# A change to a kernel

A Trainium2 kernel in Tile. Each change is traced through the code before it is run; then its result is given, and at the end why.

## The inputs

From the reference program:

~~~python
D_MODEL = 1024
BATCH = 1
SEQ = 256
DEPTH = 1
PLE_DIM = 256
MIX_WIDTH = D_MODEL
GDN_WIDTH = MIX_WIDTH // 2
HGRN_WIDTH = MIX_WIDTH - GDN_WIDTH
HEAD_DIM = 128
GDN_HEADS = GDN_WIDTH // HEAD_DIM
HGRN_HEADS = HGRN_WIDTH // HEAD_DIM
CONV_WIDTH = 4
GDN_CHUNK = 64
HGRN_CHUNK = 16
D_FF = 4 * D_MODEL
EPS = 1e-6
OFF_GDN_QKV = 0
OFF_GDN_Z = OFF_GDN_QKV + 3 * GDN_WIDTH
OFF_GDN_A = OFF_GDN_Z + GDN_WIDTH
OFF_GDN_B = OFF_GDN_A + GDN_HEADS
OFF_HG_F = OFF_GDN_B + GDN_HEADS
OFF_HG_I = OFF_HG_F + HGRN_WIDTH
OFF_HG_Q = OFF_HG_I + HGRN_WIDTH
OFF_HG_G = OFF_HG_Q + HGRN_WIDTH
IN_COLS = OFF_HG_G + HGRN_WIDTH
N_META = 16
D_MIX = D_MODEL
D_SC = D_MIX // 2
D_CF = D_MIX - D_SC
N_GROUPS_SC = 8
N_GROUPS_CF = 8
SC_WIDTH = 3
CF_WIDTH = 31
D_IN = 3 * D_SC + 2 * D_CF
PEER_HEADS = 8
PEER_N_KEYS = 128
PEER_N_EXPERTS = PEER_N_KEYS * PEER_N_KEYS
PEER_D_KEY = 256
PEER_D_HALF = PEER_D_KEY // 2
PEER_TOPK = 16
PEER_CHUNK = 256
_drawn_inputs = setup_inputs
def setup_inputs(seed=0):
    out = dict(first_inputs(seed))
    for name, value in second_inputs(seed + 1).items():
        if name != "x":
            out[name + "_2"] = value
    return out
def setup_inputs(seed=0):
    import zlib
    import numpy as np
    out = dict(_drawn_inputs(seed))
    spreads = {}
    factors = {'gdn_a_log': 3.465,
     'gdn_dt_bias': 7.044,
     'gdn_norm': 3.982,
     'hgrn_norm': 3.323,
     'post_mix_norm': 2.894,
     'pre_mlp_norm': 3.158,
     'post_mlp_norm': 9.367,
     'ple_norm': 17.365,
     'norm_mix_g_2': 3.244,
     'cf_conv_b_2': 10.276,
     'cf_ln_g_2': 26.144,
     'cf_ln_b_2': 25.012,
     'out_norm_g_sc_2': 29.18,
     'out_norm_g_cf_2': 25.795,
     'norm_ffn_g_2': 19.804,
     'final_norm_g_2': 8.018}
    for name, (base, spread) in spreads.items():
        noise = np.random.default_rng([zlib.crc32(name.encode()), seed]).standard_normal(out[name].shape)
        drawn = base * np.exp(spread * noise) if base else spread * noise
        out[name] = __import__('jax').numpy.asarray(drawn.astype(out[name].dtype))
    for name, factor in factors.items():
        out[name] = (out[name] * factor).astype(out[name].dtype)
    return out
~~~

## The kernel

This version passes the check below. Parts that the changes do not touch are left out, as marked.

~~~python
from contextlib import ExitStack
import concourse.bass as bass
import concourse.tile as tile
from concourse import mybir
from concourse._compat import with_exitstack
import concourse._compat as _compat
def _warn_once_fixed(msg, *args, **kwargs):
    pass
_compat.warn_once_per_call_stack = _warn_once_fixed
_compat.log.warn_once_per_call_stack = _warn_once_fixed
FT = mybir.dt.float32
BF = mybir.dt.bfloat16
# ... lines 13 to 15 left out
OP = mybir.AluOpType
AX = mybir.AxisListType
P = 128
T = 256
D = 1024
KT = D // P
EPS = 1e-6
NEG = -3.0e38
N_META = 16
TM = T + N_META
DBG = None
@with_exitstack
def body(ctx: ExitStack, tc: tile.TileContext, A, out):
    nc = tc.nc
    V, S, G, PE = nc.vector, nc.scalar, nc.gpsimd, nc.tensor
    def dbg(name, t, view=lambda o: o):
        if DBG is not None and name in DBG:
            nc.sync.dma_start(view(DBG[name]), t)
# ... lines 34 to 44 stand in the diff
    for c in range(2):
# ... lines 46 to 57 stand in the diff
    upper = consts.tile([P, P], FT, name="upper")
# ... lines 59 to 65 left out
    gnorm = consts.tile([P, P], FT, name="gnorm")
    hnorm = consts.tile([P, P], FT, name="hnorm")
    at = {}
    with ExitStack() as st:
        tp_ = st.enter_context(pool("init"))
        ji = tp_.tile([P, P], I32, name="ji")
        G.iota(ji, pattern=[[1, P]], base=0, channel_multiplier=-1)
        V.tensor_scalar(ident, ji, 0.0, None, op0=OP.is_equal)
        rowsrc = [("pre_mix_norm", 8), ("pre_mlp_norm", 8), ("norm_mix_g_2", 8), ("norm_ffn_g_2", 8),
# ... lines 75 to 80 left out
        for name, n in rowsrc:
            a = A[name]
            nc.scalar.dma_start(rows[0][r:r + n, :], bass.AP(tensor=a.tensor, offset=a.offset, ap=[[P, n], [1, P]]))
            at[name] = (0, r)
            r += n
        a = A["cf_conv_w_2"]
        nc.scalar.dma_start(rows[1][:124, :], bass.AP(tensor=a.tensor, offset=a.offset, ap=[[P, 124], [1, P]]))
        at["cf_conv_w_2"] = (1, 0)
        nc.scalar.dma_start(adt[:, 0:4], bc(A["gdn_a_log"], 4))
        nc.scalar.dma_start(adt[:, 4:8], bc(A["gdn_dt_bias"], 4))
# ... lines 91 to 97 stand in the diff
        V.tensor_scalar(negm, upper, 1.0, 1.0e30, op0=OP.subtract, op1=OP.mult)
        strict = tp_.tile([P, P], FT, name="strict")
        V.tensor_scalar(strict, ji, 0.0, None, op0=OP.is_gt)
        ii = tp_.tile([P, P], I32, name="ii")
        jj = tp_.tile([P, P], I32, name="jj")
        G.iota(ii, pattern=[[1, P]], base=0, channel_multiplier=0)
        G.iota(jj, pattern=[[0, P]], base=0, channel_multiplier=1)
        xj = tp_.tile([P, P], I32, name="xj")
        V.tensor_tensor(xj, ii, jj, op=OP.bitwise_xor)
        xf = tp_.tile([P, P], FT, name="xf")
        V.tensor_tensor(xf, xj, strict, op=OP.mult)
# ... lines 109 to 114 left out
        G.iota(iota16, pattern=[[1, 16]], base=0, channel_multiplier=0, allow_small_or_imprecise_dtypes=True)
    def col(name, i, n=1):
        b, r0 = at[name]
# ... lines 118 to 144 stand in the diff
            if g is None:
                S.copy(d, pt[:, :m, :np_])
# ... lines 147 to 182 stand in the diff
    uhalo = carry.tile([P, 4, 30], FT, name="uhalo")
    xhalo = carry.tile([P, 4, 2], FT, name="xhalo")
    ea = carry.tile([P, 4], FT, name="ea")
    lb = carry.tile([P, 4], FT, name="lb")
# ... lines 187 to 196 stand in the diff
            def conv(blk, ps):
# ... lines 198 to 202 left out
                S.copy(q[:, 3:], ps)
# ... lines 204 to 206 left out
                V.tensor_scalar(y, q[:, 0:P], col("gdn_conv", blk), None, op0=OP.mult)
                for k in range(1, 4):
                    V.scalar_tensor_tensor(y, q[:, k:k + P], col("gdn_conv", k * 12 + blk), y,
# ... lines 210 to 222 stand in the diff
                    S.activation(z[:, :260], ps[:, :260], AF.Silu)
                else:
# ... lines 225 to 241 stand in the diff
        S.activation(beta, a["ab"][:, 4:8], AF.Sigmoid)
# ... lines 243 to 246 left out
        S.activation(u, u, AF.Exp, scale=-1.0)
        S.activation(u, u, AF.Ln, bias=1.0)
        V.scalar_tensor_tensor(u, t, 0.0, u, op0=OP.max, op1=OP.add)
        gdec = mp.tile([P, 4], FT, name="gdec")
# ... lines 251 to 267 stand in the diff
            else:
                xn = mp.tile([P, 4, P], FT, name="vb")
                V.tensor_tensor(xn, pt, head4(beta), op=OP.mult)
            nat.append(xn)
# ... lines 272 to 288 stand in the diff
        S.copy(gs, gcR)
        kbT = m2.tile([P, 4, P], FT, name="kbT", tag="t4")
        V.tensor_tensor(kbT, bR, knT, op=OP.mult)
        gd = m2.tile([P, 4, P], FT, name="gd", tag="t4")
        V.tensor_tensor(gd, gs, over4(ident), op=OP.mult)
        gc = mp.tile([P, 4], FT, name="gc")
        V.tensor_reduce(gc, gd, axis=AX.X, op=OP.add)
        dt = mp.tile([P, 4, P], FT, name="dt")
# ... lines 297 to 308 stand in the diff
        V.tensor_tensor(qkd, qk, dt, op=OP.mult)
        X = m2.tile([P, 4, P], FT, name="X", tag="X")
# ... lines 311 to 317 stand in the diff
        S.copy(Tm, pt)
# ... lines 319 to 350 stand in the diff
            kt = mp.tile([P, 4], FT, name="kt")
# ... lines 352 to 358 stand in the diff
        else:
            eg = mp.tile([P, 4], FT, name="eg")
# ... lines 361 to 372 stand in the diff
            S.copy(vn, pu)
# ... lines 374 to 386 stand in the diff
            V.tensor_sub(lb, lgt, lgt)
# ... lines 388 to 392 left out
            V.tensor_scalar(olb, lb, -1.0, 1.0, op0=OP.mult, op1=OP.add)
        kT = mp.tile([P, 4, P], FT, name="kT")
# ... lines 395 to 401 stand in the diff
        S.activation(X_, X_, AF.Exp, scale=-1.0)
        S.activation(X_, X_, AF.Ln, bias=1.0)
        V.scalar_tensor_tensor(ca, fT, 0.0, X_, op0=OP.min, op1=OP.subtract)
        K_ = fT
        V.tensor_scalar(K_, fT, -1.0, 80.0, op0=OP.mult, op1=OP.min)
        S.activation(K_, K_, AF.Exp)
        V.tensor_tensor(K_, K_, head4(lb), op=OP.mult)
        S.activation(X_, K_, AF.Ln, bias=1.0)
# ... lines 410 to 416 stand in the diff
        for l in range(7):
# ... lines 418 to 422 left out
            cL, cR = halves(cc)
            xL, xR = halves(X_)
            S.activation(xL, cL, AF.Exp)
# ... lines 426 to 455 stand in the diff
                PE.matmul(po[:, b, :], Q_[:, b, :], S1h[:, b, :], start=False, stop=True)
        V.tensor_copy(o, po)
# ... lines 458 to 539 stand in the diff
        with ExitStack() as mx:
            mp = mx.enter_context(pool("cv"))
            m2 = mx.enter_context(pool("cv2", 2))
            x2 = mp.tile([P, KT, W], FT, name="x2")
# ... lines 544 to 551 stand in the diff
                V.memset(uc[:, :, :14], 0.0)
# ... lines 553 to 559 stand in the diff
                V.tensor_scalar(cf[:, b, :], uc[:, b, 0:P], col("cf_conv_w_2", b), col("cf_conv_b_2", b),
                                op0=OP.mult, op1=OP.add)
# ... lines 562 to 571 stand in the diff
                else:
# ... lines 573 to 579 stand in the diff
            sc = mp.tile([P, 4, P], FT, name="sc")
            def conv3(b, ps):
                V.tensor_scalar(sc[:, b, :], xv[:, b, 0:P], col("sc_conv_w_2", b), None, op0=OP.mult)
                for k in range(1, 3):
# ... lines 584 to 592 stand in the diff
                V.tensor_scalar(o, ps[:, :P], scale, bias, op0=OP.mult, op1=OP.add)
                return o
            def part_rstd(src):
                sq = mp.tile([P, 4, P], FT, name="sqc")
                V.tensor_mul(sq, src, src)
                ms = part_sum(sq, 1.0 / 512, EPS)
                S.activation(ms, ms, AF.Sqrt)
# ... lines 600 to 606 stand in the diff
            V.tensor_tensor(cf, cf, over4(rs), op=OP.mult)
            for b in range(4):
                S.activation(cf[:, b, :], cf[:, b, :], AF.Silu, scale=col("cf_ln_g_2", b), bias=col("cf_ln_b_2", b))
            for i, (src, gn) in enumerate(((sc, "out_norm_g_sc_2"), (cf, "out_norm_g_cf_2"))):
                rs = part_rstd(src)
                V.tensor_tensor(src, src, over4(rs), op=OP.mult)
# ... lines 613 to 651 stand in the diff
                S.copy(sc, ps[:, :2 * P].rearrange("p (s n) -> p s n", s=2))
# ... lines 653 to 663 left out
                V.tensor_tensor(cand, v16[:, 0, :][:, :, None].to_broadcast([P, 16, 16]),
                                v16[:, 1, :][:, None, :].to_broadcast([P, 16, 16]), op=OP.add)
# ... lines 666 to 675 left out
                for s in range(2):
# ... lines 677 to 690 left out
                    V.tensor_reduce(es, eq, axis=AX.X, op=OP.add)
# ... lines 692 to 755 stand in the diff
        "cf_conv_w_2", "cf_conv_b_2", "cf_ln_g_2", "cf_ln_b_2", "out_norm_g_sc_2", "out_norm_g_cf_2", "w_out_2",
        "norm_ffn_g_2", "peer_w_q_2", "peer_sub_keys_2", "peer_u_2", "peer_v_2", "final_norm_g_2"]
def kernel(**inputs):
# ... lines 759 to 763 left out
    for name in _INS:
        a = np.ascontiguousarray(inputs[name])
        arrays[f"in_{name}_dram"] = a
        args[name] = nc.dram_tensor(f"in_{name}_dram", a.shape, mybir.dt.from_np(a.dtype), kind="ExternalInput").ap()
    out = nc.dram_tensor("out_0_dram", (1, T, D), FT, kind="ExternalOutput").ap()
# ... lines 769 to 772 left out
~~~

## The check

Each version is built for the chip and then run in the instruction-level simulator with its race detector on. The run must end, and the outputs must be finite and agree with the reference within bounds. A version can fail by a data race, a semaphore race, a deadlock, NaN or inf, wrong values, a read of memory that it has not written, or a refusal by the build. The simulator fills memory that was never written with NaN and refuses most reads of bytes that still belong to an earlier tile. Tile gives a tile its slot at its first write; tiles of one tag take their slots in the order in which the code first writes them, while other ready work may be reordered; a deadlock over slots is found when the kernel is built.

## Change 1, to the kernel above

~~~diff
--- before.py
+++ after.py
@@ -34,11 +34,19 @@
     def pool(name, bufs=1, side="left"):
         return tc.tile_pool(name=name, bufs=bufs, side=side, reuse_waits="tile")
     consts = ctx.enter_context(pool("consts"))
-    small = ctx.enter_context(pool("small", 2))
     resid = ctx.enter_context(pool("resid"))
-    pmm = ctx.enter_context(tc.tile_pool(name="pmm", bufs=4, space=bass.MemoryType.PSUM))
-    ptp = ctx.enter_context(tc.tile_pool(name="ptp", bufs=2, space=bass.MemoryType.PSUM))
-    pva = ctx.enter_context(tc.tile_pool(name="pva", bufs=1, space=bass.MemoryType.PSUM))
+    def psum(name, bufs, cx=ctx):
+        return cx.enter_context(tc.tile_pool(name=name, bufs=bufs, space=bass.MemoryType.PSUM))
+    class Stream:
+        def __init__(self, name, pmm, ptp=None, small=None, scratch=None, ring=None, xp=None):
+            self.pmm, self.ptp, self.small, self.scratch, self.ring, self.xp = pmm, ptp, small, scratch, ring, xp
+            self.name = name
+        def mm(self, shape=(P, 512)):
+            return self.pmm.tile(list(shape), FT, name="mm" + self.name, tag="mm")
+        def tp(self):
+            if self.ptp is None:
+                return self.mm((P, 4, P))
+            return self.ptp.tile([P, 4, P], FT, name="tp" + self.name, tag="tp")
     def bc(ap, n):
         return bass.AP(tensor=ap.tensor, offset=ap.offset, ap=[[0, P], [1, n]])
     h = []
@@ -46,12 +54,14 @@
         t = resid.tile([P, D], FT, name=f"h{c}")
         nc.sync.dma_start(t, A["x"][0, c * P:(c + 1) * P, :])
         h.append(t)
-    w2p = ctx.enter_context(pool("w2", 4, "right"))
+    w2p = ctx.enter_context(pool("w2", 3, "right"))
     w1ctx = ctx.enter_context(ExitStack())
-    w1p = w1ctx.enter_context(pool("w1", 5, "right"))
-    wring = [w1p, w2p]
-    def load_w(c, w, c0, n, kt=KT, k0=0):
-        t = wring[c].tile([P, kt, n], FT, name="w", tag="w")
+    w1p = w1ctx.enter_context(pool("w1", 3, "right"))
+    p0mm, p0tp, p1mm = psum("p0mm", 2), psum("p0tp", 1), psum("p1mm", 2)
+    mixps = ctx.enter_context(ExitStack())
+    pg, ph = psum("pg", 2, mixps), psum("ph", 1, mixps)
+    def load_w(Z, w, c0, n, kt=KT, k0=0):
+        t = Z.ring.tile([P, kt, n], FT, name="w", tag="w")
         nc.sync.dma_start(t, w.rearrange("(k p) n -> p k n", p=P)[:, k0:k0 + kt, c0:c0 + n])
         return t
     ident = consts.tile([P, P], FT, name="ident")
@@ -91,7 +101,7 @@
         nc.scalar.dma_start(gnorm, bc(A["gdn_norm"], P))
         nc.scalar.dma_start(hnorm, bc(A["hgrn_norm"], P))
         for i in range(2):
-            pt = ptp.tile([P, P], FT, name="ptc", tag="tp")
+            pt = p0tp.tile([P, 4, P], FT, name="ptc", tag="tp")[:, 0, :]
             PE.transpose(pt, rows[i], ident)
             V.tensor_copy(cols[i], pt)
         V.tensor_scalar(upper, ji, 0.0, None, op0=OP.is_ge)
@@ -118,27 +128,39 @@
         return cols[b][:, r0 + i:r0 + i + n]
     pr = ctx.enter_context(pool("peer"))
     carry = ctx.enter_context(pool("carry"))
-    xpool = ctx.enter_context(pool("xT", 2))
-    aout = ctx.enter_context(pool("aout", 2))
+    st = []
+    for c in range(2):
+        st.append(Stream(str(c), (p0mm, p1mm)[c], (p0tp, None)[c],
+                         small=ctx.enter_context(pool(f"small{c}", 2)),
+                         scratch=ctx.enter_context(pool(f"scratch{c}", 2 - c)),
+                         ring=(w1p, w2p)[c], xp=ctx.enter_context(pool(f"xT{c}", 2 - c))))
+    ain = ctx.enter_context(pool("ain", 2))
+    aout1 = ctx.enter_context(pool("aout1"))
+    mixctx = ctx.enter_context(ExitStack())
+    Zg = Stream("g", pg, small=mixctx.enter_context(pool("smallg", 2)))
+    Zh = Stream("h", ph, small=mixctx.enter_context(pool("smallh", 2)))
+    mixp, mix2 = mixctx.enter_context(pool("mp")), mixctx.enter_context(pool("m2", 2))
+    a0ctx = ctx.enter_context(ExitStack())
+    aouts = [a0ctx.enter_context(pool("aout0")), aout1]
     def gain(pl, name, tag, n=D):
-        t = pl.tile([P, n], FT, name=tag)
+        t = pl.tile([P, n], FT, name="gain", tag=tag)
         nc.sync.dma_start(t, bc(A[name], n))
         return t
-    def rsqrt_of(ss, n, scale, np_=P):
-        t = small.tile([P, n], FT, name="rs", tag=f"rs{n}")
+    def rsqrt_of(Z, ss, n, scale, np_=P):
+        t = Z.small.tile([P, n], FT, name="rs", tag=f"rs{n}")
         G.tensor_scalar(t[:np_], ss[:np_], scale, EPS, op0=OP.mult, op1=OP.add)
-        r_ = small.tile([P, n], FT, name="rr", tag=f"rr{n}")
+        r_ = Z.small.tile([P, n], FT, name="rr", tag=f"rr{n}")
         G.tensor_tensor(r_[:np_], t[:np_], mhalf[:np_, :n], op=OP.pow)
         return r_
-    def row_rstd(x, pl, n=D, np_=P):
-        jk = pl.tile([P, n], FT, name="jk", tag="jk", bufs=1)
-        ss = small.tile([P, 1], FT, name="ss", tag="ss")
+    def row_rstd(Z, x, n=D, np_=P):
+        jk = Z.scratch.tile([P, n], FT, name="jk", tag="jk")
+        ss = Z.small.tile([P, 1], FT, name="ss", tag="ss")
         S.activation(jk[:np_], x, AF.Square, accum_out=ss[:np_])
-        return rsqrt_of(ss, 1, 1.0 / n, np_)
-    def transpose_in(dst, x, n, g=None, np_=P, c0=0):
+        return rsqrt_of(Z, ss, 1, 1.0 / n, np_)
+    def transpose_in(Z, dst, x, n, g=None, np_=P, c0=0):
         for k0 in range(0, n, 4):
             m = min(4, n - k0)
-            pt = ptp.tile([P, 4, P], FT, name="pt", tag="tp")
+            pt = Z.tp()
             for k in range(m):
                 PE.transpose(pt[:, k, :np_], x[:np_, (k0 + k) * P:(k0 + k + 1) * P], ident[:np_, :np_])
             d = dst[:, k0:k0 + m, c0:c0 + np_]
@@ -147,36 +169,34 @@
             else:
                 V.tensor_tensor(d, pt[:, :m, :np_],
                                 g[:, k0:k0 + m][:, :, None].to_broadcast([P, m, np_]), op=OP.mult)
-    def norm_T(dst, x, pl, gname, np_=P, c0=0):
-        r_ = row_rstd(x[:np_], pl, np_=np_)
-        xs = pl.tile([P, D], FT, name="xs", tag="jk", bufs=1)
+    def norm_T(Z, dst, x, gname, np_=P, c0=0):
+        r_ = row_rstd(Z, x[:np_], np_=np_)
+        xs = Z.scratch.tile([P, D], FT, name="xs", tag="jk")
         V.tensor_scalar(xs[:np_], x[:np_], r_[:np_], None, op0=OP.mult)
-        transpose_in(dst, xs, KT, g=col(gname, 0, 8), np_=np_, c0=c0)
-    def nat512(c, xT, w, c0):
-        ps = pmm.tile([P, 512], FT, name="ps", tag="mm")
+        transpose_in(Z, dst, xs, KT, g=col(gname, 0, 8), np_=np_, c0=c0)
+    def nat512(Z, xT, w, c0):
+        ps = Z.mm()
         for kh in range(2):
-            wt = load_w(c, w, c0, 512, kt=4, k0=kh * 4)
+            wt = load_w(Z, w, c0, 512, kt=4, k0=kh * 4)
             for k in range(4):
                 PE.matmul(ps, xT[:, kh * 4 + k, :], wt[:, k, :], start=kh + k == 0, stop=kh * 4 + k == 7)
         return ps
-    def trans_blocks(c, xT, w, c0, nb, n, evac):
+    def trans_blocks(Z, xT, w, c0, nb, n, evac):
         for b0 in range(0, nb, 2):
-            wt = load_w(c, w, c0 + b0 * P, 2 * P)
+            wt = load_w(Z, w, c0 + b0 * P, 2 * P)
             for b in range(2):
-                ps = pmm.tile([P, 512], FT, name="ps", tag="mm")
+                ps = Z.mm()
                 for k in range(KT):
                     PE.matmul(ps[:, :n], wt[:, k, b * P:(b + 1) * P], xT[:, k, :n], start=k == 0, stop=k == KT - 1)
                 evac(b0 + b, ps[:, :n])
-    def post_norm_add(y, c, pl, gt):
-        r_ = row_rstd(y, pl)
+    def post_norm_add(Z, y, c, gt):
+        r_ = row_rstd(Z, y)
         V.scalar_tensor_tensor(y, y, r_, gt, op0=OP.mult, op1=OP.mult)
         V.tensor_add(h[c], h[c], y)
     def head4(ap):
         return ap[:, :, None].to_broadcast([P, 4, P])
     def over4(ap):
         return ap[:, None, :].to_broadcast([P, 4, P])
-    def psum4(name):
-        return pmm.tile([P, 4, P], FT, name=name, tag="mm")
     S1 = carry.tile([P, 4, P], FT, name="S1")
     S1h = carry.tile([P, 4, P], FT, name="S1h")
     halo = carry.tile([P, 12, 3], FT, name="halo")
@@ -187,10 +207,11 @@
     olb = carry.tile([P, 4], FT, name="olb")
     def stage_in(c):
         o = {}
-        with ExitStack() as mx:
-            m2 = mx.enter_context(pool("ain", 2))
-            xT = xpool.tile([P, KT, P], FT, name="xT", tag="xT")
-            norm_T(xT, h[c], m2, "pre_mix_norm")
+        Z = st[c]
+        if True:
+            m2, aout = ain, aouts[c]
+            xT = Z.xp.tile([P, KT, P], FT, name="xT", tag="xT")
+            norm_T(Z, xT, h[c], "pre_mix_norm")
             w_in = A["w_in"][0]
             cv = aout.tile([P, 3, 4, P], FT, name="cv")
             cur = {}
@@ -210,13 +231,13 @@
                                            op0=OP.mult, op1=OP.add)
                 if blk % 4 == 3:
                     S.activation(cv[:, blk // 4], cv[:, blk // 4], AF.Silu)
-            trans_blocks(c, xT, w_in, 0, 12, P, conv)
+            trans_blocks(Z, xT, w_in, 0, 12, P, conv)
             o["cv"] = cv
             z = aout.tile([P, 512], FT, name="z")
             ab = aout.tile([P, 8], FT, name="ab")
             for i in (1, 0):
-                wt = load_w(c, w_in, 1536 + 260 * i, 260)
-                ps = pmm.tile([P, 512], FT, name="ps", tag="mm")
+                wt = load_w(Z, w_in, 1536 + 260 * i, 260)
+                ps = Z.mm()
                 for k in range(KT):
                     PE.matmul(ps[:, :260], xT[:, k, :], wt[:, k, :], start=k == 0, stop=k == KT - 1)
                 if i == 0:
@@ -225,17 +246,18 @@
                     V.tensor_copy(ab, ps[:, 252:260])
                     S.activation(z[:, 260:], ps[:, :252], AF.Silu)
             fT = aout.tile([P, 4, P], FT, name="fT")
-            trans_blocks(c, xT, w_in, 2056, 4, P, lambda b, ps: V.tensor_copy(fT[:, b, :], ps))
+            trans_blocks(Z, xT, w_in, 2056, 4, P, lambda b, ps: V.tensor_copy(fT[:, b, :], ps))
             qT = aout.tile([P, 4, P], FT, name="qT")
-            trans_blocks(c, xT, w_in, 3080, 4, P, lambda b, ps: S.activation(qT[:, b, :], ps, AF.Silu))
+            trans_blocks(Z, xT, w_in, 3080, 4, P, lambda b, ps: S.activation(qT[:, b, :], ps, AF.Silu))
             iN = aout.tile([P, 512], FT, name="iN")
-            V.tensor_copy(iN, nat512(c, xT, w_in, 2568))
+            V.tensor_copy(iN, nat512(Z, xT, w_in, 2568))
             gN = aout.tile([P, 512], FT, name="gN")
-            S.activation(gN, nat512(c, xT, w_in, 3592), AF.Silu)
+            S.activation(gN, nat512(Z, xT, w_in, 3592), AF.Silu)
             o.update(z=z, ab=ab, fT=fT, qT=qT, iN=iN, gN=gN)
         return o
     def gdn(c, a, mp, m2):
         cv = a["cv"]
+        Z = Zg
         if c == 0:
             S.activation(ea, adt[:, 0:4], AF.Exp)
         beta = mp.tile([P, 4], FT, name="beta")
@@ -251,17 +273,17 @@
         V.scalar_tensor_tensor(gdec, u, -1.0, ea, op0=OP.mult, op1=OP.mult)
         nat = []
         for s in range(3):
-            pt = ptp.tile([P, 4, P], FT, name="pt", tag="tp")
+            pt = Z.tp()
             for b in range(4):
                 PE.transpose(pt[:, b, :], cv[:, s, b, :], ident)
             if s < 2:
-                xn = mp.tile([P, 4, P], FT, name=f"nat{s}")
+                xn = mp.tile([P, 4, P], FT, name=f"nat{s}", tag=f"nat{s}")
                 S.copy(xn, pt)
                 sq = m2.tile([P, 4, P], FT, name="sq", tag="t4")
                 V.tensor_mul(sq, xn, xn)
-                ss = small.tile([P, 4], FT, name="ss4")
+                ss = Z.small.tile([P, 4], FT, name="ss4")
                 V.tensor_reduce(ss, sq, axis=AX.X, op=OP.add)
-                rr = rsqrt_of(ss, 4, 1.0)
+                rr = rsqrt_of(Z, ss, 4, 1.0)
                 if s == 0:
                     V.tensor_scalar(rr, rr, float(P) ** -0.5, None, op0=OP.mult)
                 V.tensor_tensor(xn, xn, head4(rr), op=OP.mult)
@@ -272,17 +294,17 @@
         qn, kn, vb = nat
         qkT = []
         for s in range(2):
-            pt = ptp.tile([P, 4, P], FT, name="pt", tag="tp")
+            pt = Z.tp()
             for b in range(4):
                 PE.transpose(pt[:, b, :], nat[s][:, b, :], ident)
             xt_ = mp.tile([P, 4, P], FT, name=f"qk{s}T")
             S.copy(xt_, pt)
             qkT.append(xt_)
         qnT, knT = qkT
-        gcR = psum4("gcR")
+        gcR = Z.mm((P, 4, P))
         for b in range(4):
             PE.matmul(gcR[:, b, :], gdec[:, b:b + 1].to_broadcast([P, P]), upper, start=True, stop=True)
-        bR = psum4("bR")
+        bR = Z.mm((P, 4, P))
         for b in range(4):
             PE.matmul(bR[:, b, :], beta[:, b:b + 1].to_broadcast([P, P]), ident, start=True, stop=True)
         gs = mp.tile([P, 4, P], FT, name="gs")
@@ -297,12 +319,12 @@
         for b in range(4):
             V.scalar_tensor_tensor(dt[:, b, :], gs[:, b, :], gc[:, b:b + 1], negm, op0=OP.subtract, op1=OP.min)
         S.activation(dt, dt, AF.Exp)
-        kb = psum4("kb")
+        kb = Z.mm((P, 4, P))
         for b in range(4):
             PE.matmul(kb[:, b, :], knT[:, b, :], kbT[:, b, :], start=True, stop=True)
         NT = mp.tile([P, 4, P], FT, name="NT")
         V.tensor_tensor(NT, kb, dt, op=OP.mult)
-        qk = psum4("qk")
+        qk = Z.mm((P, 4, P))
         for b in range(4):
             PE.matmul(qk[:, b, :], knT[:, b, :], qnT[:, b, :], start=True, stop=True)
         qkd = mp.tile([P, 4, P], FT, name="qkd")
@@ -311,7 +333,7 @@
         nm = m2.tile([P, 4, P], FT, name="nm", tag="nm")
         V.tensor_tensor(nm, NT, over4(lev[:, 0, :]), op=OP.mult)
         V.tensor_tensor(X, over4(ident), nm, op=OP.subtract)
-        pt = ptp.tile([P, 4, P], FT, name="pt", tag="tp")
+        pt = Z.tp()
         for b in range(4):
             PE.transpose(pt[:, b, :], X[:, b, :], ident)
         Tm = m2.tile([P, 4, P], FT, name="Tm", tag="Tm")
@@ -319,32 +341,32 @@
         for l in range(1, 7):
             nm = m2.tile([P, 4, P], FT, name="nm", tag="nm")
             V.tensor_tensor(nm, NT, over4(lev[:, l, :]), op=OP.mult)
-            py = psum4("py")
+            py = Z.mm((P, 4, P))
             for b in range(4):
                 PE.matmul(py[:, b, :], nm[:, b, :], Tm[:, b, :], start=True, stop=True)
             y = mp.tile([P, 4, P], FT, name="y", tag="y")
             S.copy(y, py)
-            pz = psum4("pz")
+            pz = Z.mm((P, 4, P))
             for b in range(4):
                 PE.matmul(pz[:, b, :], y[:, b, :], X[:, b, :], start=True, stop=True)
             X2 = m2.tile([P, 4, P], FT, name="X", tag="X")
             V.tensor_tensor(X2, X, pz, op=OP.subtract)
             if l < 6:
-                pz2 = psum4("pz")
+                pz2 = Z.mm((P, 4, P))
                 for b in range(4):
                     PE.matmul(pz2[:, b, :], X[:, b, :], y[:, b, :], start=True, stop=True)
                 T2 = m2.tile([P, 4, P], FT, name="Tm", tag="Tm")
                 V.tensor_tensor(T2, Tm, pz2, op=OP.subtract)
                 Tm = T2
             X = X2
-        o = mp.tile([P, 4, P], FT, name="oa")
+        o = mp.tile([P, 4, P], FT, name="oa", tag="nat0")
         vn = mp.tile([P, 4, P], FT, name="vn", tag="y")
         if c == 0:
-            pu = psum4("pu")
+            pu = Z.mm((P, 4, P))
             for b in range(4):
                 PE.matmul(pu[:, b, :], X[:, b, :], vb[:, b, :], start=True, stop=True)
             S.copy(vn, pu)
-            po = psum4("po")
+            po = Z.mm((P, 4, P))
             for b in range(4):
                 PE.matmul(po[:, b, :], qkd[:, b, :], vn[:, b, :], start=True, stop=True)
             V.tensor_copy(o, po)
@@ -352,7 +374,7 @@
             V.tensor_tensor(kt, gs[:, :, P - 1], gc, op=OP.subtract)
             S.activation(kt, kt, AF.Exp)
             V.tensor_tensor(kn, kn, head4(kt), op=OP.mult)
-            p1 = psum4("p1")
+            p1 = Z.mm((P, 4, P))
             for b in range(4):
                 PE.matmul(p1[:, b, :], kn[:, b, :], vn[:, b, :], start=True, stop=True)
             S.copy(S1, p1)
@@ -361,12 +383,12 @@
             S.activation(eg, gc, AF.Exp)
             V.tensor_mul(eg, eg, beta)
             V.tensor_tensor(kn, kn, head4(eg), op=OP.mult)
-            pw = psum4("pw")
+            pw = Z.mm((P, 4, P))
             for b in range(4):
                 PE.matmul(pw[:, b, :], kn[:, b, :], X[:, b, :], start=True, stop=True)
             wT = m2.tile([P, 4, P], FT, name="wT", tag="Tm")
             V.tensor_scalar(wT, pw, -1.0, None, op0=OP.mult)
-            pu = psum4("pu")
+            pu = Z.mm((P, 4, P))
             for b in range(4):
                 PE.matmul(pu[:, b, :], X[:, b, :], vb[:, b, :], start=True, stop=False)
                 PE.matmul(pu[:, b, :], wT[:, b, :], S1[:, b, :], start=False, stop=True)
@@ -374,13 +396,14 @@
             S.activation(gs, gs, AF.Exp)
             qg = m2.tile([P, 4, P], FT, name="qg", tag="t4")
             V.tensor_tensor(qg, qnT, gs, op=OP.mult)
-            po = psum4("po")
+            po = Z.mm((P, 4, P))
             for b in range(4):
                 PE.matmul(po[:, b, :], qg[:, b, :], S1[:, b, :], start=True, stop=False)
                 PE.matmul(po[:, b, :], qkd[:, b, :], vn[:, b, :], start=False, stop=True)
             V.tensor_copy(o, po)
         return o
     def hgrn(c, a, mp, m2):
+        Z = Zh
         fT, qT, iN = a["fT"], a["qT"], a["iN"]
         if c == 0:
             lgt = col("hgrn_lb_logits", 0, 4)
@@ -395,7 +418,7 @@
         S.activation(kT, fT, AF.Sigmoid, scale=-1.0)
         V.tensor_tensor(kT, kT, head4(olb), op=OP.mult)
         ca = mp.tile([P, 4, P], FT, name="ca")
-        cc = mp.tile([P, 4, P], FT, name="cc")
+        cc = mp.tile([P, 4, P], FT, name="cc", tag="cc")
         X_ = mp.tile([P, 4, P], FT, name="Xh")
         Q_ = mp.tile([P, 4, P], FT, name="Qh")
         S.activation(X_, fT, AF.Abs)
@@ -410,7 +433,7 @@
         V.tensor_add(ca, ca, X_)
         V.memset(cc, 0.0)
         att = mp.tile([P, 4, P], FT, name="att")
-        pa = psum4("pa")
+        pa = Z.mm((P, 4, P))
         for b in range(4):
             PE.matmul(pa[:, b, :], kT[:, b, :], qT[:, b, :], start=True, stop=True)
         V.tensor_tensor(att, pa, over4(ident), op=OP.mult)
@@ -426,30 +449,30 @@
             S.activation(xR, aR, AF.Exp)
             V.tensor_mul(Q_, qT, X_)
             V.tensor_mul(K_, kT, X_)
-            pa = psum4("pa")
+            pa = Z.mm((P, 4, P))
             for b in range(4):
                 PE.matmul(pa[:, b, :], K_[:, b, :], Q_[:, b, :], start=True, stop=True)
             V.copy_predicated(att, over4(lev[:, l, :]).bitcast(U32), pa)
             n = 4 * P // (2 * s)
             V.tensor_tensor(cL, cL, aR[:, :, s - 1:s].to_broadcast([P, n, s]), op=OP.add)
             V.tensor_tensor(aR, aR, aL[:, :, s - 1:s].to_broadcast([P, n, s]), op=OP.add)
-        o = mp.tile([P, 4, P], FT, name="ob")
+        o = mp.tile([P, 4, P], FT, name="ob", tag="cc")
         if c == 0:
             S.activation(X_, cc, AF.Exp)
             V.tensor_mul(K_, kT, X_)
-            pt = ptp.tile([P, 4, P], FT, name="pt", tag="tp")
+            pt = Z.tp()
             for b in range(4):
                 PE.transpose(pt[:, b, :], K_[:, b, :], ident)
             ksn = mp.tile([P, 4, P], FT, name="ksn", tag="Xh")
             S.copy(ksn, pt)
-            p1 = psum4("p1")
+            p1 = Z.mm((P, 4, P))
             for b in range(4):
                 PE.matmul(p1[:, b, :], ksn[:, b, :], iN[:, b * P:(b + 1) * P], start=True, stop=True)
             S.copy(S1h, p1)
         else:
             S.activation(X_, ca, AF.Exp)
             V.tensor_mul(Q_, qT, X_)
-        po = psum4("po")
+        po = Z.mm((P, 4, P))
         for b in range(4):
             PE.matmul(po[:, b, :], att[:, b, :], iN[:, b * P:(b + 1) * P], start=True, stop=c == 0)
             if c == 1:
@@ -458,82 +481,81 @@
         return o
     def stage_mix(c, a):
         rows_ = slice(c * P, (c + 1) * P)
-        with ExitStack() as mx:
-            mp = mx.enter_context(pool("mp"))
-            m2 = mx.enter_context(pool("m2", 2))
-            oa = gdn(c, a, mp, m2)
-            ob = hgrn(c, a, mp, m2)
-            dbg("oa_raw", oa, lambda o: o[rows_].rearrange("p (h d) -> p h d", h=4))
-            dbg("ob_raw", ob, lambda o: o[rows_].rearrange("p (h d) -> p h d", h=4))
-            mixT = xpool.tile([P, KT, P], FT, name="mixT", tag="xT")
-            for i, (o, gt, wn) in enumerate(((oa, a["z"], gnorm), (ob, a["gN"], hnorm))):
-                sq = m2.tile([P, 4, P], FT, name="sq", tag="t4")
-                V.tensor_mul(sq, o, o)
-                ss = small.tile([P, 4], FT, name="ss4")
-                V.tensor_reduce(ss, sq, axis=AX.X, op=OP.add)
-                rr = rsqrt_of(ss, 4, 1.0 / P)
-                V.tensor_tensor(o, o, head4(rr), op=OP.mult)
-                V.tensor_tensor(o, o, over4(wn), op=OP.mult)
-                V.tensor_tensor(o, o, gt.rearrange("p (h d) -> p h d", h=4), op=OP.mult)
-                dbg("mix", o, lambda q: q[rows_, i * 512:(i + 1) * 512].rearrange("p (h d) -> p h d", h=4))
-                transpose_in(mixT[:, i * 4:(i + 1) * 4, :], o.rearrange("p h d -> p (h d)"), 4)
+        mixT = st[c].xp.tile([P, KT, P], FT, name="mixT", tag="xT")
+        for i in range(2):
+            o = (gdn, hgrn)[i](c, a, mixp, mix2)
+            Z, gt, wn = ((Zg, a["z"], gnorm), (Zh, a["gN"], hnorm))[i]
+            dbg(("oa_raw", "ob_raw")[i], o, lambda o: o[rows_].rearrange("p (h d) -> p h d", h=4))
+            sq = mix2.tile([P, 4, P], FT, name="sq", tag=("t4", "t4h")[i], bufs=2 - i)
+            V.tensor_mul(sq, o, o)
+            ss = Z.small.tile([P, 4], FT, name="ss4")
+            V.tensor_reduce(ss, sq, axis=AX.X, op=OP.add)
+            rr = rsqrt_of(Z, ss, 4, 1.0 / P)
+            V.tensor_tensor(o, o, head4(rr), op=OP.mult)
+            V.tensor_tensor(o, o, over4(wn), op=OP.mult)
+            V.tensor_tensor(o, o, gt.rearrange("p (h d) -> p h d", h=4), op=OP.mult)
+            dbg("mix", o, lambda q: q[rows_, i * 512:(i + 1) * 512].rearrange("p (h d) -> p h d", h=4))
+            transpose_in(Z, mixT[:, i * 4:(i + 1) * 4, :], o.rearrange("p h d -> p (h d)"), 4)
         return mixT
     def stage_mlp(c, mixT):
+        Z = st[c]
         rows_ = slice(c * P, (c + 1) * P)
         with ExitStack() as mx:
             mp = mx.enter_context(pool("mlp"))
             m2 = mx.enter_context(pool("mlp2", 2))
-            gt = gain(m2, "post_mix_norm", "gb")
-            gt2 = gain(m2, "post_mlp_norm", "gb")
-            y = mp.tile([P, D], FT, name="y")
+            m1 = mp
+            gt = gain(m1, "post_mix_norm", "gb")
+            y = mp.tile([P, D], FT, name="y", tag="y")
             for n in range(2):
-                S.copy(y[:, n * 512:(n + 1) * 512], nat512(c, mixT, A["w_out"][0], n * 512))
-            post_norm_add(y, c, mp, gt)
+                S.copy(y[:, n * 512:(n + 1) * 512], nat512(Z, mixT, A["w_out"][0], n * 512))
+            post_norm_add(Z, y, c, gt)
             dbg("h1", h[c], lambda o: o[rows_])
-            xT = xpool.tile([P, KT, P], FT, name="xT", tag="xT")
-            norm_T(xT, h[c], mp, "pre_mlp_norm")
+            xT = Z.xp.tile([P, KT, P], FT, name="xT", tag="xT")
+            norm_T(Z, xT, h[c], "pre_mlp_norm")
             uT = mp.tile([P, 32, P], FT, name="uT")
             def relu2(b, ps):
                 r_ = m2.tile([P, P], FT, name="relu")
                 S.activation(r_, ps, AF.Relu)
                 V.tensor_mul(uT[:, b, :], r_, r_)
-            trans_blocks(c, xT, A["w_mlp_up"][0], 0, 32, P, relu2)
-            acc = [pmm.tile([P, 512], FT, name="dn", tag="mm") for i in range(2)]
+            trans_blocks(Z, xT, A["w_mlp_up"][0], 0, 32, P, relu2)
+            acc = [Z.mm() for i in range(2)]
             for kc in range(16):
-                wt = load_w(c, A["w_mlp_down"][0], 0, D, kt=2, k0=kc * 2)
+                wt = load_w(Z, A["w_mlp_down"][0], 0, D, kt=2, k0=kc * 2)
                 for k in range(2):
                     kk = kc * 2 + k
                     for n in range(2):
                         PE.matmul(acc[n], uT[:, kk, :], wt[:, k, n * 512:(n + 1) * 512], start=kk == 0, stop=kk == 31)
-            y = mp.tile([P, D], FT, name="y")
+            y = mp.tile([P, D], FT, name="y", tag="y")
             for n in range(2):
                 S.copy(y[:, n * 512:(n + 1) * 512], acc[n])
-            post_norm_add(y, c, mp, gt2)
+            gt = gain(m1, "post_mlp_norm", "gb")
+            post_norm_add(Z, y, c, gt)
             dbg("h2", h[c], lambda o: o[rows_])
-            gt = gain(m2, "ple_norm", "gb")
+            gt = gain(m1, "ple_norm", "gb")
             pn = mp.tile([P, 2 * P], FT, name="pn")
             nc.sync.dma_start(pn, A["p"][0, 0, rows_, :])
             pT = mp.tile([P, 2, P], FT, name="pT")
-            transpose_in(pT, pn, 2)
-            wt = load_w(c, A["w_ple_proj"][0], 0, D, kt=2)
-            e = mp.tile([P, D], FT, name="e")
+            transpose_in(Z, pT, pn, 2)
+            wt = load_w(Z, A["w_ple_proj"][0], 0, D, kt=2)
+            e = mp.tile([P, D], FT, name="e", tag="y")
             for n in range(2):
-                ps = pmm.tile([P, 512], FT, name="ps", tag="mm")
+                ps = Z.mm()
                 for k in range(2):
                     PE.matmul(ps, pT[:, k, :], wt[:, k, n * 512:(n + 1) * 512], start=k == 0, stop=k == 1)
                 S.copy(e[:, n * 512:(n + 1) * 512], ps)
-            r_ = row_rstd(e, mp)
+            r_ = row_rstd(Z, e)
             V.scalar_tensor_tensor(e, e, r_, gt, op0=OP.mult, op1=OP.mult)
-            xT = xpool.tile([P, KT, P], FT, name="xT", tag="xT")
-            transpose_in(xT, h[c], KT)
+            xT = Z.xp.tile([P, KT, P], FT, name="xT", tag="xT")
+            transpose_in(Z, xT, h[c], KT)
             for n in range(2):
                 ns = slice(n * 512, (n + 1) * 512)
-                sg = m2.tile([P, 512], FT, name="sg")
-                S.activation(sg, nat512(c, xT, A["w_ple_gate"][0], n * 512), AF.Sigmoid)
+                sg = m1.tile([P, 512], FT, name="sg")
+                S.activation(sg, nat512(Z, xT, A["w_ple_gate"][0], n * 512), AF.Sigmoid)
                 V.tensor_mul(sg, sg, e[:, ns])
                 V.tensor_add(h[c][:, ns], h[c][:, ns], sg)
             dbg("h3", h[c], lambda o: o[rows_])
     def stage_conv(c):
+        Z = st[c]
         rows_ = slice(c * P, (c + 1) * P)
         M = N_META if c == 0 else 0
         W = P + M
@@ -544,8 +566,8 @@
             if c == 0:
                 mt = mp.tile([P, D], FT, name="mt")
                 nc.sync.dma_start(mt[:N_META], A["meta_tokens_2"])
-                norm_T(x2, mt, mp, "norm_mix_g_2", np_=N_META, c0=0)
-            norm_T(x2, h[c], mp, "norm_mix_g_2", c0=M)
+                norm_T(Z, x2, mt, "norm_mix_g_2", np_=N_META, c0=0)
+            norm_T(Z, x2, h[c], "norm_mix_g_2", c0=M)
             w2 = A["w_in_2"][0]
             uc = mp.tile([P, 4, 30 + P], FT, name="uc")
             if c == 0:
@@ -553,7 +575,7 @@
             else:
                 V.tensor_copy(uc[:, :, :30], uhalo)
             sg = mp.tile([P, 4, W], FT, name="sgg")
-            trans_blocks(c, x2, w2, 2048, 4, W, lambda b, ps: S.activation(sg[:, b, :], ps, AF.Sigmoid))
+            trans_blocks(Z, x2, w2, 2048, 4, W, lambda b, ps: S.activation(sg[:, b, :], ps, AF.Sigmoid))
             cf = mp.tile([P, 4, P], FT, name="cf")
             def conv31(b, ps):
                 V.tensor_tensor(uc[:, b, 30 - M:], ps, sg[:, b, :], op=OP.mult)
@@ -562,10 +584,10 @@
                 for k in range(1, 31):
                     V.scalar_tensor_tensor(cf[:, b, :], uc[:, b, k:k + P], col("cf_conv_w_2", k * 4 + b), cf[:, b, :],
                                            op0=OP.mult, op1=OP.add)
-            trans_blocks(c, x2, w2, 1536, 4, W, conv31)
+            trans_blocks(Z, x2, w2, 1536, 4, W, conv31)
             xv = mp.tile([P, 4, 2 + P], FT, name="xv")
             xm = mp.tile([P, 4, W], FT, name="xm")
-            trans_blocks(c, x2, w2, 0, 4, W, lambda b, ps: S.copy(xm[:, b, :], ps))
+            trans_blocks(Z, x2, w2, 0, 4, W, lambda b, ps: S.copy(xm[:, b, :], ps))
             def cxv(b, ps):
                 if c == 0:
                     V.tensor_tensor(xv[:, b, :], ps[:, M - 2:], xm[:, b, M - 2:], op=OP.mult)
@@ -573,7 +595,7 @@
                     V.tensor_tensor(xv[:, b, 2:], ps, xm[:, b, :], op=OP.mult)
             if c == 1:
                 V.tensor_copy(xv[:, :, 0:2], xhalo)
-            trans_blocks(c, x2, w2, 1024, 4, W, cxv)
+            trans_blocks(Z, x2, w2, 1024, 4, W, cxv)
             if c == 0:
                 V.tensor_copy(uhalo, uc[:, :, P:])
                 V.tensor_copy(xhalo, xv[:, :, P:])
@@ -584,9 +606,9 @@
                     V.scalar_tensor_tensor(sc[:, b, :], xv[:, b, k:k + P], col("sc_conv_w_2", k * 4 + b),
                                            sc[:, b, :], op0=OP.mult, op1=OP.add)
                 V.tensor_tensor(sc[:, b, :], ps, sc[:, b, :], op=OP.mult)
-            trans_blocks(c, x2[:, :, M:], w2, 512, 4, P, conv3)
+            trans_blocks(Z, x2[:, :, M:], w2, 512, 4, P, conv3)
             def part_sum(src, scale, bias):
-                ps = pmm.tile([P, 512], FT, name="psm", tag="mm")
+                ps = Z.mm()
                 for b in range(4):
                     PE.matmul(ps[:, :P], ones, src[:, b, :], start=b == 0, stop=b == 3)
                 o = m2.tile([P, P], FT, name="psm_")
@@ -600,7 +622,7 @@
                 o = m2.tile([P, P], FT, name="rstdc")
                 V.reciprocal(o, ms)
                 return o
-            y2 = xpool.tile([P, KT, P], FT, name="y2", tag="xT")
+            y2 = Z.xp.tile([P, KT, P], FT, name="y2", tag="xT")
             mu = part_sum(cf, 1.0 / 512, 0.0)
             V.tensor_tensor(cf, cf, over4(mu), op=OP.subtract)
             rs = part_rstd(cf)
@@ -613,39 +635,48 @@
                 V.tensor_tensor(y2[:, i * 4:(i + 1) * 4, :], src, head4(col(gn, 0, 4)), op=OP.mult)
             for n in range(2):
                 ns = slice(n * 512, (n + 1) * 512)
-                V.tensor_tensor(h[c][:, ns], nat512(c, y2, A["w_out_2"][0], n * 512), h[c][:, ns], op=OP.add)
+                V.tensor_tensor(h[c][:, ns], nat512(Z, y2, A["w_out_2"][0], n * 512), h[c][:, ns], op=OP.add)
             dbg("h4", h[c], lambda o: o[rows_])
     hn = [pr.tile([P, D], FT, name=f"hn{c}") for c in range(2)]
     idx = [pr.tile([P, P], I32, name=f"idx{c}") for c in range(2)]
     gates = [pr.tile([P, 8, 16], FT, name=f"gates{c}") for c in range(2)]
     act = [pr.tile([P, P], FT, name=f"act{c}") for c in range(2)]
     skT = []
-    def keys(mp):
-        sk = mp.tile([P, 16, P], FT, name="sk")
-        nc.sync.dma_start(sk, A["peer_sub_keys_2"][0].rearrange("h s n d -> n (h s) d"))
+    def keys(Z, mp):
         t = mp.tile([P, 16, P], FT, name="skT")
-        for g in range(4):
-            pt = ptp.tile([P, 4, P], FT, name="pt", tag="tp")
-            for k in range(4):
-                PE.transpose(pt[:, k, :], sk[:, g * 4 + k, :], ident)
-            S.copy(t[:, g * 4:(g + 1) * 4, :], pt)
+        src = A["peer_sub_keys_2"][0].rearrange("h s n d -> n (h s) d")
+        for i in range(2):
+            sk = Z.scratch.tile([P, 8, P], FT, name="sk", tag="jk")
+            nc.sync.dma_start(sk, src[:, i * 8:(i + 1) * 8, :])
+            for g in range(2):
+                pt = Z.tp()
+                for k in range(4):
+                    PE.transpose(pt[:, k, :], sk[:, g * 4 + k, :], ident)
+                S.copy(t[:, i * 8 + g * 4:i * 8 + (g + 1) * 4, :], pt)
         return t
-    def stage_route(c):
+    key_t = []
+    def stage_hn(c, mp):
         rows_ = slice(c * P, (c + 1) * P)
-        with ExitStack() as mx:
-            mp = mx.enter_context(pool("rt"))
-            m2 = mx.enter_context(pool("rt2", 2))
-            gt = gain(mp, "norm_ffn_g_2", "gffn")
-            skT = keys(mp)
-            r_ = row_rstd(h[c], mp)
-            V.scalar_tensor_tensor(hn[c], h[c], r_, gt, op0=OP.mult, op1=OP.mult)
-            xT = xpool.tile([P, KT, P], FT, name="xT", tag="xT")
-            transpose_in(xT, hn[c], KT)
+        if True:
+            Z = st[c]
+            Z.ring = w2p
+            nc.sync.dma_start(hn[c], bc(A["norm_ffn_g_2"], D))
+            if not key_t:
+                key_t.append(keys(Z, mp))
+            skT = key_t[0]
+            r_ = row_rstd(Z, h[c])
+            V.scalar_tensor_tensor(hn[c], h[c], r_, hn[c], op0=OP.mult, op1=OP.mult)
+            xT = Z.xp.tile([P, KT, P], FT, name="xT", tag="xT")
+            transpose_in(Z, xT, hn[c], KT)
             dbg("hn4", hn[c], lambda o: o[rows_])
-            for hd in range(8):
+        return xT, skT
+    def route(c, hd, xT, skT, m2):
+        Z = st[c]
+        if True:
+            if True:
                 qh = m2.tile([P, 2, P], FT, name="qh")
-                trans_blocks(c, xT, A["peer_w_q_2"][0], hd * 256, 2, P, lambda b, ps: S.copy(qh[:, b, :], ps))
-                ps = pmm.tile([P, 512], FT, name="pss", tag="mm")
+                trans_blocks(Z, xT, A["peer_w_q_2"][0], hd * 256, 2, P, lambda b, ps: S.copy(qh[:, b, :], ps))
+                ps = Z.mm()
                 sc = m2.tile([P, 2, P], FT, name="scores")
                 for s in range(2):
                     PE.matmul(ps[:, s * P:(s + 1) * P], qh[:, s, :], skT[:, hd * 2 + s, :], start=True, stop=True)
@@ -692,64 +723,70 @@
                     sel.append(es)
                 V.scalar_tensor_tensor(idx[c][:, hd * 16:(hd + 1) * 16], sel[0], 128.0, sel[1],
                                        op0=OP.mult, op1=OP.add)
-            dbg("idx", idx[c], lambda o: o[rows_])
-            dbg("gates", gates[c], lambda o: o[rows_].rearrange("p (h k) -> p h k", h=8))
-    def stage_experts(c, gb, wk):
+    def experts(c, hd, acc, gb, wk):
+        hs = slice(hd * 16, hd * 16 + 16)
+        for s in range(hd * 16, hd * 16 + 16):
+            rw = gb.tile([P, D], FT, name="rw")
+            G.indirect_dma_start(out=rw, out_offset=None, in_=A["peer_u_2"][0],
+                                 in_offset=bass.IndirectOffsetOnAxis(ap=idx[c][:, s:s + 1], axis=0))
+            V.tensor_tensor_reduce(rw, rw, hn[c], 1.0, 0.0, OP.mult, OP.add, accum_out=act[c][:, s:s + 1])
+        wg = wk.tile([P, 16], FT, name="wg", bufs=2)
+        S.activation(wg, act[c][:, hs], AF.Gelu_apprx_tanh)
+        V.tensor_mul(wg, wg, gates[c][:, hd, :])
+        for k in range(16):
+            s = hd * 16 + k
+            rw = gb.tile([P, D], FT, name="rw")
+            G.indirect_dma_start(out=rw, out_offset=None, in_=A["peer_v_2"][0],
+                                 in_offset=bass.IndirectOffsetOnAxis(ap=idx[c][:, s:s + 1], axis=0))
+            if VDVE(c, k):
+                V.scalar_tensor_tensor(h[c], rw, wg[:, k:k + 1], h[c], op0=OP.mult, op1=OP.add)
+            else:
+                dg = wk.tile([P, P], FT, name="dg", bufs=3)
+                S.activation(dg, ident, AF.Copy, scale=wg[:, k:k + 1])
+                first = hd == 0 and not any(not VDVE(c, j) for j in range(k))
+                last = hd == 7 and not any(not VDVE(c, j) for j in range(k + 1, 16))
+                for n in range(2):
+                    PE.matmul(acc[:, n * 512:(n + 1) * 512], dg, rw[:, n * 512:(n + 1) * 512], start=first, stop=last)
+    def stage_peer(c, mp, m2, gb, wk):
+        rows_ = slice(c * P, (c + 1) * P)
+        xT, skT = stage_hn(c, mp)
         acc = pva.tile([P, D], FT, name="vacc")
         for hd in range(8):
-            hs = slice(hd * 16, hd * 16 + 16)
-            for s in range(hd * 16, hd * 16 + 16):
-                rw = gb.tile([P, D], FT, name="rw")
-                G.indirect_dma_start(out=rw, out_offset=None, in_=A["peer_u_2"][0],
-                                     in_offset=bass.IndirectOffsetOnAxis(ap=idx[c][:, s:s + 1], axis=0))
-                V.tensor_tensor_reduce(rw, rw, hn[c], 1.0, 0.0, OP.mult, OP.add, accum_out=act[c][:, s:s + 1])
-            wg = wk.tile([P, 16], FT, name="wg")
-            S.activation(wg, act[c][:, hs], AF.Gelu_apprx_tanh)
-            V.tensor_mul(wg, wg, gates[c][:, hd, :])
-            for k in range(16):
-                s = hd * 16 + k
-                rw = gb.tile([P, D], FT, name="rw")
-                G.indirect_dma_start(out=rw, out_offset=None, in_=A["peer_v_2"][0],
-                                     in_offset=bass.IndirectOffsetOnAxis(ap=idx[c][:, s:s + 1], axis=0))
-                if VDVE(c, k):
-                    V.scalar_tensor_tensor(h[c], rw, wg[:, k:k + 1], h[c], op0=OP.mult, op1=OP.add)
-                else:
-                    dg = wk.tile([P, P], FT, name="dg", bufs=3)
-                    S.activation(dg, ident, AF.Copy, scale=wg[:, k:k + 1])
-                    first, last = hd == 0 and k == VFIRST(c), hd == 7 and k == VLAST(c)
-                    for n in range(2):
-                        PE.matmul(acc[:, n * 512:(n + 1) * 512], dg, rw[:, n * 512:(n + 1) * 512], start=first, stop=last)
+            route(c, hd, xT, skT, m2)
+            experts(c, hd, acc, gb, wk)
+        dbg("idx", idx[c], lambda o: o[rows_])
+        dbg("gates", gates[c], lambda o: o[rows_].rearrange("p (h k) -> p h k", h=8))
         for n in range(2):
             ns = slice(n * 512, (n + 1) * 512)
             V.tensor_tensor(h[c][:, ns], acc[:, ns], h[c][:, ns], op=OP.add)
-        dbg("h5", h[c], lambda o: o[c * P:(c + 1) * P])
-        gfin = gain(wk, "final_norm_g_2", "gfin")
-        r_ = row_rstd(h[c], wk)
-        V.scalar_tensor_tensor(h[c], h[c], r_, gfin, op0=OP.mult, op1=OP.mult)
-        nc.sync.dma_start(out[0, c * P:(c + 1) * P, :], h[c])
-    a0 = stage_in(0)
-    mixT = stage_mix(0, a0)
+        dbg("h5", h[c], lambda o: o[rows_])
+        nc.sync.dma_start(hn[c], bc(A["final_norm_g_2"], D))
+        r_ = row_rstd(st[c], h[c])
+        V.scalar_tensor_tensor(h[c], h[c], r_, hn[c], op0=OP.mult, op1=OP.mult)
+        nc.sync.dma_start(out[0, rows_, :], h[c])
+    with tc.high_priority(offset=100000):
+        a0 = stage_in(0)
+        mixT0 = stage_mix(0, a0)
+    a0ctx.close()
     a1 = stage_in(1)
+    mixT1 = stage_mix(1, a1)
+    mixps.close()
     with tc.high_priority(offset=100000):
-        stage_mlp(0, mixT)
+        stage_mlp(0, mixT0)
         stage_conv(0)
-        stage_route(0)
-    w1ctx.close()
-    gb = ctx.enter_context(pool("gb", 7, "right"))
-    wk = ctx.enter_context(pool("wk", 1, "right"))
-    with tc.high_priority(offset=50000):
-        stage_experts(0, gb, wk)
-    mixT = stage_mix(1, a1)
-    stage_mlp(1, mixT)
+        w1ctx.close()
+        rt = ctx.enter_context(pool("rt", 1, "right"))
+        rt2 = ctx.enter_context(pool("rt2", 2, "right"))
+        gb = ctx.enter_context(pool("gb", 6, "right"))
+        wk = ctx.enter_context(pool("wk", 1, "right"))
+        pva = psum("pva", 1)
+        stage_peer(0, rt, rt2, gb, wk)
+    mixctx.close()
+    stage_mlp(1, mixT1)
     stage_conv(1)
-    stage_route(1)
-    stage_experts(1, gb, wk)
+    stage_peer(1, rt, rt2, gb, wk)
 def VDVE(c, k):
-    return k % 4 == 3
-def VFIRST(c):
-    return 0
-def VLAST(c):
-    return 14
+    return k % 2 == 1
 _INS = ["x", "p", "pre_mix_norm", "w_in", "gdn_conv", "gdn_a_log", "gdn_dt_bias", "gdn_norm", "hgrn_lb_logits",
         "hgrn_norm", "w_out", "post_mix_norm", "pre_mlp_norm", "w_mlp_up", "w_mlp_down", "post_mlp_norm",
         "w_ple_proj", "ple_norm", "w_ple_gate", "meta_tokens_2", "norm_mix_g_2", "w_in_2", "sc_conv_w_2",
~~~

### Trace

1. Hunks in order.
 - PSUM pools become p0mm 2, p0tp 1, p1mm 2, pg 2, ph 1, with pva opened later. `Stream` bundles pools. The weight rings w2 and w1 drop to 3 slots each.
 - The init transpose uses a slice of a `p0tp` tile.
 - small, scratch and xT pools become per stream. `ain`, `aout1`, mp and m2 are long-lived; `aout0` sits on top.
 - Helpers take `Z`; `jk`/`xs` move to `Z.scratch`.
 - gdn and hgrn use `Zg` and `Zh`; `oa` shares tag `nat0`, `ob` shares tag `cc`.
 - stage_mix is rewritten around a two-trip loop, with new tag `t4h`.
 - stage_mlp has one `gb` slot, and `e` takes tag `y`.
 - Conv changes only its pools.
 - keys are loaded in two halves. `hn[c]` first carries the gain. Route and experts interleave by head.
 - The driver order, the pool closes and `VDVE` (now k % 2) change.

2. PSUM banks. Mixing phase: 2+1+2+2+1 = 8, exactly the bank count. A [P,4,P] or [P,512] fp32 tile is 2048 B, one bank. After `mixps.close()` five remain. `acc` is [P,1024], two banks, giving 7. pg and ph were opened last, so closing them is last-in-first-out. It fits.

3. Left stack order: consts, resid, peer, carry, small/scratch/xT for 0 and 1, ain, aout1, smallg, smallh, mp, m2, aout0. `a0ctx.close()` removes the top. mlp and cv open and close inside their stages. rt, rt2, gb and wk go right, after w1 has left the top of that side. At `mixctx.close()` the left top is m2. Each close matches the top.

4. SBUF at stage_mlp(0), the tightest point, since mixctx is still open:
 - consts about 8,300; resid 8,192;
 - rings 2 × 3 × 8,320 = 49,920 (the 260-column tile sets the size);
 - peer 11,264; carry about 4,900; scratch 12,288; xT 12,288;
 - ain about 1,100 (its tile lines are left out);
 - aout1 16,416; mp 16 × 2,048 + 256 = 33,024; m2 16,384 + 2,048 = 18,432; smalls about 1,536;
 - mlp 4,096 + 4,096 + 16,384 + 1,024 + 1,024 + 2,048 = 28,672; mlp2 1,024.
 
 Sum about 207,400 B. The Trainium skill gives about 208 KiB usable, 212,992 B. About 5,400 B remain, and some tile lines in consts, ain, gdn and hgrn are left out, so this sum is an estimate with a real residue of doubt.

5. Other phases. With aout0 open in place of mlp: 207,400 − 29,696 + 16,416 = about 194,100 B. conv(0): x2 4,608, mt 4,096, uc 2,528, sgg 2,304, cf 2,048, xv 2,080, xm 2,304, sc 2,048, sqc 2,048 = 24,064, plus cv2 2,048; less than mlp. peer(0): left about 127,700; right 24,960 + 8,192 + 24,576 + about 1,700. That leaves about 25,000 B for two buffers of rt2, whose printed tiles are around 1 KiB each.

6. Can a one-slot tag wait on a tile that is read later? xT1 has one slot. stage_in(1) reads xT through its last `nat512(Z, xT, w_in, 3592)`; mixT is first written in stage_mix's `transpose_in`. In mlp(1), mixT is consumed by `w_out` before the next norm_T. That xT ends with `w_mlp_up`, the next with `w_ple_gate`, and y2 ends with `w_out_2` before the peer xT. Every release precedes the next first write in code order.

7. Tag `nat0`: qn is read for the last time by `PE.transpose(pt[:, b, :], nat[s][:, b, :], ident)`; only kn is scaled later. `oa` is written at `V.tensor_copy(o, po)`. No overlap.

8. Tag `cc`: `o = mp.tile(..., tag="cc")` stands before `S.activation(X_, cc, AF.Exp)`, which looks like a live cc losing its slot. The slot is given at the first write, `V.tensor_copy(o, po)`, which follows that read. Closed.

9. Ring pg, two slots: gcR and bR are held together; `S.copy(gs, gcR)` and the kbT multiply free them before kb. Loop trip l=1: py is copied to y, pz is subtracted into X2, pz2 into T2, each evacuated before a third is needed. l=6 skips pz2. c=1: pw, pu, po in turn. ph, one slot: each pa is consumed by `copy_predicated` before the next; pt is copied before p1. In po, each b opens and closes before the next start, so a cleared bank's bits harm no open sum.

10. p0mm and p1mm: the two `acc` tiles fill both slots for kk 0..31, and no other `Z.mm()` or `Z.tp()` falls between, though stream 1's tp shares that ring. y is copied out before row_rstd and later transposes.

11. mlp tags: the `gb` tile of post_mix is read in the first post_norm_add; the second gain comes after it, the third after the second. The second y is consumed before e is written, and e is last read by `V.tensor_mul(sg, sg, e[:, ns])`. Scratch with one slot: jk is dead once the square is done, then xs takes it, and its transposes precede the next jk.

12. `hn[c]`: the gain is DMAed in, then `scalar_tensor_tensor(hn, h, r_, hn)` reads and writes the same elements. Nothing reads hn as activations before that. The final gain overwrites it after the last expert read in code order; Tile tracks this write-after-read.

13. keys: i=0 fills skT blocks 0..7 with sk[0..7]; g=1 writes 4..7. i=1 fills 8..15. All 16 are covered. `key_t` makes chunk 1 reuse the rt tile, which stays open.

14. Experts: at hd=0, k=0 `first` is True for both n, one bank each. k=2 sees j=0 as a matmul, so it is False. Odd k goes to VectorE. At hd=7, k=14 only j=15 remains, a VectorE one, so `last` is True. k=12 gives False. Chunk 1 restarts acc after chunk 0's final add.

15. Does shared w2 deadlock? Stream 0 takes it in stage_peer(0), coded between stage_in(1) and stage_mlp(1). mlp(1)'s loads queue behind route(0)'s, and route(0) depends only on earlier code. pva waits for pg, thus the gdn half of mix(1), also earlier and not dependent on peer(0). High priority blocked on normal work adds delay, not a cycle.

16. Names: `st = []` follows the end of the init `with`. pva is bound before stage_peer runs. `small`, `pmm`, `ptp` and `mp` in route could survive only in left-out lines, which cannot be judged; no printed line keeps one.

17. Weighing: no printed line gives a race, a cycle or a wrong value. The riskiest new access is `ob` in cc's slot, closed by its first write coming after the Exp read. What remains is the space at mlp(0), estimated under the limit. The forecast is a pass.

Verdict before the run: it passes the check (chance of passing: 79 in 100).

### Result

The version passed the check.

## Why change 1 passed

A near version deadlocked:

~~~text
DeadlockException: Deadlock detected!
Tile jk_6395 (needed by I-6397, InstActivation from kernel.py::158) is waiting for a slot of tag 'jk' (without tag= or offset=, a tile's tag is its name) of pool 'scratch1' (bufs=1); all of that tag's slots are held by gain_6393.
Tile w_7210 (needed by I-7211, InstDMACopy from kernel.py::65) is waiting for a slot of tag 'w' (without tag= or offset=, a tile's tag is its name) of pool 'w2' (bufs=3); all of that tag's slots are held by w_6418, w_6682, w_6946.
If the tiles on a line above must be live at the same time, raise bufs= for their tag or give some of them another tag.
  line 806, in kernel: with tile.TileContext(nc) as tc:
~~~

From that version to this one:

~~~diff
--- before.py
+++ after.py
@@ -661,10 +661,10 @@
             Z = st[c]
             Z.ring = w2p
-            gt = gain(Z.scratch, "norm_ffn_g_2", "jk")
+            nc.sync.dma_start(hn[c], bc(A["norm_ffn_g_2"], D))
             if not key_t:
                 key_t.append(keys(Z, mp))
             skT = key_t[0]
             r_ = row_rstd(Z, h[c])
-            V.scalar_tensor_tensor(hn[c], h[c], r_, gt, op0=OP.mult, op1=OP.mult)
+            V.scalar_tensor_tensor(hn[c], h[c], r_, hn[c], op0=OP.mult, op1=OP.mult)
             xT = Z.xp.tile([P, KT, P], FT, name="xT", tag="xT")
             transpose_in(Z, xT, hn[c], KT)
@@ -761,7 +761,7 @@
             V.tensor_tensor(h[c][:, ns], acc[:, ns], h[c][:, ns], op=OP.add)
         dbg("h5", h[c], lambda o: o[rows_])
-        gfin = gain(st[c].scratch, "final_norm_g_2", "jk")
+        nc.sync.dma_start(hn[c], bc(A["final_norm_g_2"], D))
         r_ = row_rstd(st[c], h[c])
-        V.scalar_tensor_tensor(h[c], h[c], r_, gfin, op0=OP.mult, op1=OP.mult)
+        V.scalar_tensor_tensor(h[c], h[c], r_, hn[c], op0=OP.mult, op1=OP.mult)
         nc.sync.dma_start(out[0, rows_, :], h[c])
     with tc.high_priority(offset=100000):
~~~

The tight spot is tag `jk` of chunk 1's scratch pool: `pool(f"scratch{c}", 2 - c)` gives one slot. The near version put the gain there with `gain(Z.scratch, "norm_ffn_g_2", "jk")`, called `row_rstd(Z, h[c])`, whose `jk` tile needs the same slot, and read `gt` only afterwards. The activation waits for the gain's slot, and the gain is released only by a multiply that needs the activation's result. The message says this: `jk_6395` waits, and the slot is held by `gain_6393`. The gain is likely the `norm_ffn_g_2` one, since the `w` tiles named have higher numbers and the final gain has no weight loads after it. The line on `w_7210` is likely a consequence: loads of later route heads behind the stalled chain.

This version writes the gain into `hn[c]`, a separate tile of pool `peer`, by `nc.sync.dma_start(hn[c], bc(A["norm_ffn_g_2"], D))`. The multiply reads it and overwrites it in place. In chunk 1's pool tag `jk` then holds only `jk` and `xs`, each dead before the next is written; the halves `sk` are loaded once, through chunk 0's scratch, because `key_t` is filled there. The final gain is handled likewise; its old form has the same cycle in chunk 1 by reading, not run separately. The rule, from the message and code: a tile still to be read must not hold the only slot that a step needs when that read depends on the step's result.

On a chip. No chip run of this version is shown, and a pass in the simulator leaves that open.

The trace in hindsight. Steps 11 and 12 decide it together: scratch's one slot passes from `jk` to `xs`, and the gain sits in `hn[c]`. Neither says that this placement is what avoids a cycle, and step 17 names `ob` in `cc` as riskiest instead.

Step 4, "smalls about 1,536": the printed tags are three per pool, two buffers, four pools, which at 32 bytes padded gives 768. The sum becomes about 206,600 and stays under about 208 KiB. Apart from consts, ain and the small tiles of mp, whose lines are left out in whole or in part, the other terms recount as written.

Step 9, "each pa is consumed by `copy_predicated` before the next", is false for the first `pa`: `V.tensor_tensor(att, pa, over4(ident), op=OP.mult)` reads it. That read also comes before the next `pa`, so the one slot of `ph` is still enough.

Steps 4, 5 and 16 rest partly on left-out lines. The pass settles their doubts over space and leftover names, and the deadlock question of step 15.

To carry over. When a pool is cut to one buffer or a tile moves into a shared tag, check that no tile of that tag is still to be read after a helper call that writes another tile of the tag.
